# A change to a kernel

A Trainium2 kernel in Tile. Each change is traced through the code before it is run; then its result is given, and at the end why.

## The inputs

From the reference program:

~~~python
D_MODEL = 1024
BATCH = 1
SEQ = 256
DEPTH = 2
GRID_W = 64
CTX_LEN = 256
N_MIXERS = 2
N_A_LAYERS = (DEPTH + N_MIXERS - 1) // N_MIXERS
N_B_LAYERS = DEPTH // N_MIXERS
NORM_EPS = 1e-6
N_MOD = 6
CONV_W = 4
CONV_PAD = (2, 1)
LRU_WIDTH = D_MODEL
LRU_HEADS = 4
LRU_BLOCK = LRU_WIDTH // LRU_HEADS
LRU_C = 8.0
DN_QK_HEADS = 8
DN_V_HEADS = 16
DN_HEAD_K = 128
DN_HEAD_V = 128
DN_KEY_DIM = DN_QK_HEADS * DN_HEAD_K
DN_VAL_DIM = DN_V_HEADS * DN_HEAD_V
DN_CONV_DIM = 2 * DN_KEY_DIM + DN_VAL_DIM
DN_IN_DIM = DN_CONV_DIM + DN_VAL_DIM + 4 * DN_V_HEADS
DN_CHUNK = 64
D_FF = -(-8 * D_MODEL // (3 * 256)) * 256
kernel_name = 'hybrid_rglru_gdn_prefix_ctx_dit'
_drawn_inputs = setup_inputs
def setup_inputs(seed: int = 0) -> dict:
    key = jax.random.key(seed)
    ks = jax.random.split(key, 26)
    f32 = jnp.float32
    D = D_MODEL
    def nrm(k, shape, scale):
        return scale * jax.random.normal(k, shape, f32)
    lam_u = jax.random.uniform(ks[12], (N_A_LAYERS, 2, LRU_WIDTH), f32, 0.9, 0.999)
    lam_a = lam_u ** (1.0 / LRU_C)
    dt = jnp.exp(jax.random.uniform(ks[17], (N_B_LAYERS, 2, DN_V_HEADS), f32, math.log(1e-3), math.log(1e-1)))
    return {
        'x': nrm(ks[0], (BATCH, SEQ, D), 1.0),
        'c': nrm(ks[1], (BATCH, D), 1.0),
        'ctx': nrm(ks[2], (BATCH, CTX_LEN, D), 1.0),
        'c_ctx': nrm(ks[3], (D,), 1.0),
        'ada_w': nrm(ks[4], (DEPTH, D, N_MOD * D), D ** -0.5),
        'ada_b': nrm(ks[5], (DEPTH, N_MOD * D), 0.01),
        'norm_g': 1.0 + nrm(ks[6], (DEPTH, 2, D), 0.02),
        'final_norm_g': 1.0 + nrm(ks[7], (D,), 0.02),
        'rg_w_in': nrm(ks[8], (N_A_LAYERS, D, 2 * LRU_WIDTH), D ** -0.5),
        'rg_b_in': nrm(ks[9], (N_A_LAYERS, 2 * LRU_WIDTH), 0.01),
        'rg_conv_w': nrm(ks[10], (N_A_LAYERS, CONV_W, LRU_WIDTH), CONV_W ** -0.5),
        'rg_conv_b': nrm(ks[11], (N_A_LAYERS, LRU_WIDTH), 0.01),
        'rg_gate_w': nrm(ks[13], (N_A_LAYERS, 2, 2, LRU_HEADS, LRU_BLOCK, LRU_BLOCK), LRU_BLOCK ** -0.5),
        'rg_gate_b': nrm(ks[14], (N_A_LAYERS, 2, 2, LRU_WIDTH), 0.01),
        'rg_lambda': jnp.log(lam_a) - jnp.log1p(-lam_a),
        'rg_w_out': nrm(ks[15], (N_A_LAYERS, LRU_WIDTH, D), LRU_WIDTH ** -0.5),
        'rg_b_out': nrm(ks[16], (N_A_LAYERS, D), 0.01),
        'dn_w_in': nrm(ks[18], (N_B_LAYERS, D, DN_IN_DIM), D ** -0.5),
        'dn_conv_w': nrm(ks[19], (N_B_LAYERS, CONV_W, DN_CONV_DIM), CONV_W ** -0.5),
        'dn_a_log': jnp.log(jax.random.uniform(ks[20], (N_B_LAYERS, 2, DN_V_HEADS), f32, 1.0, 16.0)),
        'dn_dt_bias': dt + jnp.log(-jnp.expm1(-dt)),
        'dn_norm_w': 1.0 + nrm(ks[21], (N_B_LAYERS, DN_HEAD_V), 0.02),
        'dn_w_out': nrm(ks[22], (N_B_LAYERS, DN_VAL_DIM, D), DN_VAL_DIM ** -0.5),
        'ffn_w_gu': nrm(ks[23], (DEPTH, D, 2 * D_FF), D ** -0.5),
        'ffn_w_down': nrm(ks[24], (DEPTH, D_FF, D), D_FF ** -0.5),
    }
def setup_inputs(seed=0):
    import zlib
    import numpy as np
    out = dict(_drawn_inputs(seed))
    spreads = {}
    factors = {'norm_g': 2.731,
     'final_norm_g': 8.211,
     'rg_gate_b': 8.0,
     'rg_b_out': 40.124,
     'dn_norm_w': 26.935}
    for name, (base, spread) in spreads.items():
        noise = np.random.default_rng([zlib.crc32(name.encode()), seed]).standard_normal(out[name].shape)
        drawn = base * np.exp(spread * noise) if base else spread * noise
        out[name] = __import__('jax').numpy.asarray(drawn.astype(out[name].dtype))
    for name, factor in factors.items():
        out[name] = (out[name] * factor).astype(out[name].dtype)
    return out
~~~

## The kernel

This version passes the check below. Parts that the changes do not touch are left out, as marked.

~~~python
from contextlib import ExitStack
import numpy as np
import concourse.bass as bass
import concourse.tile as tile
from concourse import mybir
from concourse._compat import with_exitstack
F32 = mybir.dt.float32
F32R = mybir.dt.float32r
AF = mybir.ActivationFunctionType
OP = mybir.AluOpType
PSUM = bass.MemoryType.PSUM
DRAM = bass.MemoryType.DRAM
D = 1024
NK = 8
EPS = 1e-6
FF = 22
NQK = 8
# ... lines 18 to 27 left out
def hybrid_block(ctx: ExitStack, tc: tile.TileContext, I, out, dbg=None):
    nc = tc.nc
    T, V, S, G = nc.tensor, nc.vector, nc.scalar, nc.gpsimd
    dbg = dbg or {}
    def dump(name, ap):
        if name in dbg:
            nc.sync.dma_start(out=dbg[name], in_=ap)
    cp = ctx.enter_context(tc.tile_pool(name="consts", bufs=1))
    wp = ctx.enter_context(tc.tile_pool(name="weights", bufs=2))
# ... lines 37 to 43 stand in the diff
        t = tp.tile([128, 512], dt, tag=tag, bufs=bufs, name=name)
        return t[:, :cols] if cols != 512 else t
    def small(shape, name, tag=None, bufs=2):
        return cur["small"].tile(shape, F32, tag=tag or name, bufs=bufs, name=name)
    sm = cp.tile([128, SM_COLS], F32, name="sm")
    nc.sync.dma_start(out=sm, in_=I["small"])
# ... lines 50 to 53 left out
    xp = xp_cm.__enter__()
# ... lines 55 to 57 left out
    dr = ctx.enter_context(tc.tile_pool(name="dr", bufs=1, space=DRAM))
    x2d = dr.tile([128, NK, 256], F32, name="x2d")
    ident = cp.tile([128, 128], F32, name="ident")
    G.memset(ident, 0.0)
    G.affine_select(out=ident, in_=ident, pattern=[[-1, 128]], compare_op=OP.not_equal, fill=1.0, base=0,
                    channel_multiplier=1)
    ones = cp.tile([128, 128], F32, name="ones")
    G.memset(ones, 1.0)
    ncol = cp.tile([128, 1], F32, name="ncol")
    G.memset(ncol, 1.0 / (32 * D))
    nhalf = cp.tile([128, 16], F32, name="nhalf")
    G.memset(nhalf, -0.5)
    cs = cp.tile([128, NK, 32], F32, name="cs")
    G.memset(cs, 0.0)
    S.activation(cs[:, :, 0:2], P("c").rearrange("p (v k) -> p k v", v=2), AF.Silu)
    def raw_load(src, cols=1024):
        r = wp.tile([128, 1024], F32, tag="raw", bufs=NB["raw"], name="raw")
        nc.sync.dma_start(out=r[:, :cols], in_=src)
        return r
    def weight(src, cols=1024, lo_eng=None):
        r = raw_load(src, cols)
# ... lines 79 to 85 stand in the diff
        T.matmul(ps, wh, xl, start=False, stop=False)
        T.matmul(ps, wl, xh, start=False, stop=stop)
    def split(src, hi, lo, lo_eng=None):
# ... lines 89 to 95 stand in the diff
        for k in range(NK):
            r = raw_load(I["ada_w"][l, m, k])
# ... lines 98 to 103 stand in the diff
        for t in range(2):
            T.transpose(pt[:, 128 * t:128 * t + 128], ev[:, 128 * t:128 * t + 128], ident)
        b = P("ada_b")[:, (l * 6 + m) * 8:(l * 6 + m) * 8 + 8]
# ... lines 107 to 112 stand in the diff
        V.scalar_tensor_tensor(a, mods[l][:, m], 1.0,
                               P("norm_g")[:, o:o + 8].rearrange("p (k o) -> p k o", o=1).to_broadcast([128, NK, 2]),
                               OP.add, OP.mult)
        return a
    def rstd(xs, n):
        ps = bank("mm", "ps_ss")
        for k in range(NK):
            sq = tmp(n, name="sq")
# ... lines 121 to 126 left out
            T.matmul(ps[32 * g:32 * g + 32, 0:n], ones[:, 0:32], sq, start=(k < 4), stop=(k >= 4))
        s1 = tmp(n, name="s1")
        S.activation(s1, ps[:, 0:n], AF.Copy)
        nb = n // 128
        p2 = bank("mm", "ps_ms")
        for c in range(nb):
            T.matmul(p2[:, c:c + 1], s1[:, 128 * c:128 * c + 128], ncol, start=True, stop=True)
        ms = small([128, 4], "ms")
        V.tensor_scalar(ms[:, 0:nb], p2[:, 0:nb], EPS, None, OP.add)
        rs = small([128, 4], "rs")
        G.tensor_tensor(rs[:, 0:nb], ms[:, 0:nb], nhalf[:, 0:nb], OP.pow)
        dg = tmp(n, name="dg")
        V.tensor_tensor(dg.rearrange("p (c i) -> p c i", i=128),
                        ident.rearrange("p (o i) -> p o i", o=1).to_broadcast([128, nb, 128]),
                        rs[:, 0:nb].rearrange("p (c o) -> p c o", o=1).to_broadcast([128, nb, 128]), OP.mult)
        p3 = bank("mm", "ps_rs")
        T.matmul(p3[:, 0:n], ones, dg, start=True, stop=True)
        return p3
    def normed(xs, n, gn, shift, hh, hl):
        r = rstd(lambda k: [a for a, _ in xs(k)], n)
        for k in range(NK):
            xn = tmp(n, name="xn")
            h = tmp(n, name="h")
            c0 = 0
            for ap, v in xs(k):
                w = ap.shape[-1]
                V.tensor_tensor(xn[:, c0:c0 + w], ap, r[:, c0:c0 + w], OP.mult)
                S.activation(h[:, c0:c0 + w], xn[:, c0:c0 + w], AF.Identity, scale=gn[:, k, v:v + 1],
                             bias=shift[:, k, v:v + 1])
                c0 += w
            split(h, hh[:, k, 0:n], hl[:, k, 0:n])
    def both(t):
        return lambda k: [(t[:, k, 0:256], 1), (t[:, k, 256:512], 0)]
# ... lines 160 to 167 stand in the diff
        V.reciprocal(d, d)
        V.tensor_tensor(e, e, d, OP.mult)
        V.tensor_tensor(q, e, e, OP.mult)
        V.tensor_scalar(d, q, 1.0 / 19, None, OP.mult)
        for c in (17, 15, 13, 11, 9, 7, 5, 3):
            V.scalar_tensor_tensor(d, d, 1.0 / c, q, OP.add, OP.mult)
        V.scalar_tensor_tensor(d, d, 1.0, e, OP.add, OP.mult)
        V.tensor_scalar(d, d, 2.0, None, OP.mult)
        V.scalar_tensor_tensor(d, z, 0.0, d, OP.max, OP.add)
# ... lines 177 to 183 stand in the diff
    V.tensor_scalar(spm4, spl, -4.0, None, OP.mult)
    gbh = cp.tile([128, 32], F32, name="gbh")
    V.tensor_scalar(gbh, P("gate_b"), 0.5, None, OP.mult)
    hh = hp.tile([128, NK, 512], F32R, name="hh", tag="hh")
    hl = hp.tile([128, NK, 512], F32R, name="hl", tag="hl")
    normed(both(x), 512, g01, mods[0][:, 0], hh, hl)
    m0_cm = tc.tile_pool(name="mix0", bufs=2)
    m0 = m0_cm.__enter__()
    oh = m0.tile([128, NK, 512], F32R, name="oh", bufs=1)
# ... lines 193 to 198 stand in the diff
            mm3(ps[:, 0:n], wmap(wh, k), wmap(wl, k), a, b, k == 0, k == n_k - 1)
        return ps
    hx = lambda k: (hh[:, k, :], hl[:, k, :])
    U = {}
    def rg_u(h):
        for j in range(2):
            t = 2 * h + j
            ps = product(I["rg_w_in"][t], NK, hx, 512)
            up = m0.tile([128, 2, 259], F32, tag="upad", bufs=2, name="up")
            G.memset(up[:, :, 0:2], 0.0)
            G.memset(up[:, :, 258:259], 0.0)
# ... lines 210 to 214 left out
            V.tensor_scalar(u3, up[:, :, 0:256], cw[:, t:t + 1], P("conv_b")[:, t:t + 1], OP.mult, OP.add)
            for i in range(1, 4):
                V.scalar_tensor_tensor(u3, up[:, :, i:i + 256], cw[:, 8 * i + t:8 * i + t + 1], u3, OP.mult, OP.add)
# ... lines 218 to 227 left out
            S.activation(y, ps, AF.Gelu_apprx_tanh, bias=P("b_in")[:, 8 + t:9 + t])
            Y[t] = y
    H = {}
    def rg_gates(h):
# ... lines 232 to 237 stand in the diff
                for g in range(2):
                    ps = bank("mm", "ps_g")
                    for k in range(2):
                        o = (g * 2 + k) * 256 + 128 * j
                        _, uh, ul = U[2 * h + k]
                        mm3(ps, wh[:, o:o + 128], wl[:, o:o + 128], uh, ul, k == 0, k == 1)
                    pg.append(ps)
                i = d * 8 + t
                tr = tmp(name="tr")
                S.activation(tr, pg[0], AF.Tanh, scale=0.5, bias=gbh[:, (d * 2) * 8 + t:(d * 2) * 8 + t + 1])
                iu = m0.tile([128, 512], F32, tag="iu", bufs=4, name="iu")
                S.activation(iu, pg[1], AF.Tanh, scale=0.5, bias=gbh[:, (d * 2 + 1) * 8 + t:(d * 2 + 1) * 8 + t + 1])
                V.scalar_tensor_tensor(iu, iu, 1.0, U[t][0], OP.add, OP.mult)
                th = tmp(name="th")
                S.activation(th, tr, AF.Tanh, scale=sp2[:, i:i + 1], bias=sp2[:, i:i + 1])
                S.activation(tr, tr, AF.Exp, scale=spm4[:, i:i + 1], bias=spm4[:, i:i + 1])
                V.scalar_tensor_tensor(th, tr, 1.0, th, OP.add, OP.mult)
                a = m0.tile([128, 512], F32, tag="a", bufs=4, name="a")
                V.tensor_scalar(a, th, -1.0, 1.0, OP.mult, OP.add)
                nv = m0.tile([128, 512], F32, tag="nv", bufs=4, name="nv")
                V.scalar_tensor_tensor(nv, th, 2.0, th, OP.subtract, OP.mult)
                parts.append((d, t, a, nv, iu))
# ... lines 260 to 262 left out
        for d, t, a, nv, iu in parts:
            V.tensor_tensor(iu, nv, iu, OP.mult)
            s = nv
            if d == 0:
                V.tensor_tensor_scan(s, a, iu, 0.0, OP.mult, OP.add)
            else:
                V.tensor_tensor_scan(s[:, 255::-1], a[:, 255::-1], iu[:, 255::-1], 0.0, OP.mult, OP.add)
                V.tensor_tensor_scan(s[:, 511:255:-1], a[:, 511:255:-1], iu[:, 511:255:-1], s[:, 0:1],
                                     OP.mult, OP.add)
# ... lines 272 to 275 left out
    def rg_out(h):
        for j in range(2):
            t = 2 * h + j
            f, b = H[t]
# ... lines 280 to 285 stand in the diff
    rg_y(0)
    rg_out(0)
    rg_u(2)
    rg_gates(1)
    rg_y(1)
    rg_out(1)
    rg_u(3)
    rg_gates(2)
    rg_y(2)
    rg_out(2)
# ... lines 296 to 302 stand in the diff
    for t in range(NK):
        ps = product(I["rg_w_out"][t], NK, lambda k: (oh[:, k, :], ol[:, k, :]), 512)
        y = tmp(name="yo")
        for v, c0 in ((1, 0), (0, 256)):
            S.activation(y[:, c0:c0 + 256], ps[:, c0:c0 + 256], AF.Identity, scale=mods[0][:, 2, t, v:v + 1],
                         bias=gb[:, t, v:v + 1])
        V.tensor_tensor(x[:, t, :], x[:, t, :], y, OP.add)
    m0_cm.__exit__(None, None, None)
    def ffn(l, xs, n, upd, hh, hl, gn):
        normed(xs, n, gn, mods[l][:, 3], hh, hl)
        cm = tc.tile_pool(name=f"ffn{l}", bufs=1)
        fp = cm.__enter__()
        fh = fp.tile([128, FF, n], F32R, name="fh")
        fl = fp.tile([128, FF, n], F32R, name="fl")
        for j in range(FF):
# ... lines 318 to 320 left out
            sg = tmp(n, name="sg")
            S.activation(sg, pg[:, 0:n], AF.Silu)
            V.tensor_tensor(sg, sg, pu[:, 0:n], OP.mult)
            split(sg, fh[:, j, :], fl[:, j, :])
        for t in range(NK):
            ps = bank("mm", "ps_dn")
# ... lines 327 to 342 stand in the diff
        V.scalar_tensor_tensor(x[:, t, 0:256], ps[:, 0:256], mods[0][:, 5, t, 1:2], x[:, t, 0:256], OP.mult, OP.add)
# ... lines 344 to 357 stand in the diff
    normed(lambda k: [(x[:, k, 0:256], 1), (x2[:, k, :], 0)], 512, g11, mods[1][:, 0], hh, hl)
    xp_cm.__exit__(None, None, None)
    nc.sync.dma_start(out=x2d, in_=x2)
    x2_cm.__exit__(None, None, None)
    dn_cm = tc.tile_pool(name="dnet", bufs=1)
    dn = dn_cm.__enter__()
# ... lines 364 to 373 stand in the diff
        return t
    ut = [tri("ut0", None, 0.0, 1.0, 1), tri("ut1", None, 0.0, 1.0, -1)]
    cap0 = tri("cap0", None, -1e30, 0.0, 1)
    capn = tri("capn", None, 1e30, 0.0, 1)
    cap1 = tri("cap1", None, -1e30, 0.0, -1)
    ps = product(I["dn_w_in"][48], NK, hx1, 512)
    baT = tmp(name="baT")
    S.activation(baT[0:64, :], ps[0:64, :], AF.Copy)
    pt = bank("tr", "ps_ba")
# ... lines 383 to 398 stand in the diff
    ps = bank("tr", "ps_gc")
    g4 = ga.rearrange("p c (d h) -> p c d h", d=2)
    for d in range(2):
        T.matmul(ps[:, 64 * d:64 * d + 64], ut[d], g4[:, :, d, :], start=True, stop=True)
    T.matmul(ps[:, 128:256], ones, ga.rearrange("p c h -> p (c h)"), start=True, stop=True)
    gc = dn.tile([128, 4, 2, 16], F32, name="gc")
    V.tensor_copy(gc, ps[:, 0:128].rearrange("p (d c h) -> p c d h", d=2, c=4))
    egl = dn.tile([128, 4, 2, 16], F32, name="egl")
    eglc = dn.tile([128, 4, 2, 16], F32, name="eglc")
    tot = ps[:, 128:256].rearrange("p (c d h) -> p c d h", c=4, d=2)
    V.tensor_tensor(eglc, tot, gc, OP.subtract)
    S.activation(egl, tot, AF.Exp)
    S.activation(eglc, eglc, AF.Exp)
    negc = dn.tile([128, 4, 2, 16], F32, name="negc")
    S.activation(negc, gc, AF.Exp)
    V.tensor_scalar(negc, negc, -1.0, None, OP.mult)
    rows = dr.tile([128, 128], F32, name="rows")
    pt = bank("tr", "ps_gt")
    T.transpose(pt[:, 0:128], gc.rearrange("p c d h -> p (c d h)"), ident)
    gr = tmp(128, name="gr")
# ... lines 419 to 424 stand in the diff
        up = dn.tile([128, 2, 259], F32, tag="upad", bufs=2, name="up")
        G.memset(up[:, 0:ns, 0:2], 0.0)
        G.memset(up[:, 0:ns, 258:259], 0.0)
        S.activation(up[:, 0:ns, 2:258], ps[:, 0:256 * ns].rearrange("p (s t) -> p s t", s=ns), AF.Copy)
        cw = P("dconv_w")
        u = tmp(256 * ns, name="cu")
        u3 = u.rearrange("p (s t) -> p s t", s=ns)
        V.tensor_scalar(u3, up[:, 0:ns, 0:256], cw[:, tile_i:tile_i + 1], None, OP.mult)
        for i in range(1, 4):
            V.scalar_tensor_tensor(u3, up[:, 0:ns, i:i + 256], cw[:, 32 * i + tile_i:32 * i + tile_i + 1], u3,
                                   OP.mult, OP.add)
        th = tmp(256 * ns, name="cth")
        S.activation(th, u, AF.Tanh, scale=0.5)
        V.scalar_tensor_tensor(dst, th, 1.0, u, OP.add, OP.mult)
    A = {}
    GT = {}
# ... lines 441 to 464 stand in the diff
            conv_silu(ps, 16 + 2 * h + j, 2, v2)
            pt = bank("tr", "ps_vt")
            for c in range(4):
# ... lines 468 to 482 stand in the diff
    def colb(c, d, h0, n):
        return gc[:, c, d, h0:h0 + n].rearrange("p (h o) -> p h o", o=1).to_broadcast([128, n, 128])
    def stage_e(g):
        t = GT[g] = {}
        gn = t["gn"] = dn.tile([128, 32, 128], F32, tag="gn", bufs=2, name="gn")
# ... lines 488 to 508 stand in the diff
                G.tensor_tensor(e, e, colb(c, d, 4 * g, 4), OP.subtract)
                G.tensor_tensor(e, e, (cap0, capn)[d].rearrange("p (o i) -> p o i", o=1).to_broadcast([128, 4, 128]),
                                OP.add)
# ... lines 512 to 518 stand in the diff
        for q in range(2):
            a = A[2 * g + q]
            V.tensor_tensor(bt[:, :, :, 2 * q:2 * q + 2],
                            beta.rearrange("p c (d h) -> p c d h", d=2)[:, :, :, 4 * g + 2 * q:4 * g + 2 * q + 2],
                            a["rk2"].rearrange("p (c o r) -> p c o r", o=1, r=1).to_broadcast([128, 4, 2, 2]), OP.mult)
        V.tensor_scalar(nbt, bt, -1.0, None, OP.mult)
        V.tensor_tensor(wc[:, :, 0], bt[:, :, 0], eglc[:, :, 0, 4 * g:4 * g + 4], OP.mult)
# ... lines 526 to 547 stand in the diff
                        hv = 2 * q + j
                        s = sidx(c, d, hv)
                        V.scalar_tensor_tensor(gn[:, s, :], pg[:, 128 * c:128 * c + 128], nbt[:, c, d, hv:hv + 1],
                                               gn[:, s, :], OP.mult, OP.mult)
        w = dn.tile([128, 32, 32], F32, tag="lane", bufs=3, name="lw")
        for b in range(4):
            r = slice(32 * b, 32 * b + 32)
            V.transpose(w[r], gn[r, :, 32 * b:32 * b + 32].rearrange("p s f -> p f s"))
        V.memset(w.rearrange("p a b -> p (a b)")[:, 0:1024:33], 1.0)
        m = dn.tile([128, 256], F32, tag="lmul", bufs=1, name="lmul")
        for c in range(1, 31):
            n = 31 - c
            mt = m[:, 0:n * c].rearrange("p (a b) -> p a b", b=c)
            V.tensor_tensor(mt, w[:, c + 1:, c:c + 1].to_broadcast([128, n, c]),
                            w[:, c:c + 1, 0:c].to_broadcast([128, n, c]), OP.mult)
            V.tensor_tensor(w[:, c + 1:, 0:c], w[:, c + 1:, 0:c], mt, OP.add)
        dd = dn.tile([128, 32, 32], F32, tag="lane", bufs=3, name="ld")
        dt = dn.tile([128, 32, 32], F32, tag="lane", bufs=3, name="ldt")
# ... lines 566 to 568 left out
    def stage_l(g, dd, dt):
        gn = GT[g]["gn"]
        xo = dn.tile([128, 16, 64], F32, tag="xo", bufs=1, name="xo")
        G.memset(xo, 0.0)
        g5 = gn.rearrange("p (c d h) i -> p c d h i", d=2, h=4)
# ... lines 574 to 578 left out
        w1 = dn.tile([128, 32, 32], F32, tag="lane", bufs=3, name="lw1")
        for half in range(2):
            sl = range(16 * half, 16 * half + 16)
            ps = bank("tr", "ps_w1")
            for s in sl:
                o = 32 * (s - 16 * half)
                for a, b in ((0, 1), (2, 3)):
                    T.matmul(ps[R[b], o:o + 32], gn[R[a], s, R[b]], dt[R[a], s, :], start=True, stop=True)
# ... lines 587 to 596 left out
        for half in range(2):
            ps = bank("tr", "ps_z")
            for s in range(16 * half, 16 * half + 16):
                o = 32 * (s - 16 * half)
                d = (s // 4) % 2
                for a, b in ((0, 1), (2, 3)):
                    if d == 0 or a == 2:
                        T.matmul(ps[R[a], o:o + 32], w1[R[b], s, :], dd[R[b], s, :], start=True, stop=True)
                    if d == 1 or a == 0:
                        T.matmul(ps[R[b], o:o + 32], dd[R[b], s, :], w1[R[b], s, :], start=True, stop=True)
# ... lines 607 to 614 left out
        G.memset(g5[R[0], :, 1, :, R[1]], 0.0)
        G.memset(g5[R[2], :, 1, :, R[3]], 0.0)
        for d in range(2):
            w2 = dn.tile([128, 16, 64], F32, tag="lane", bufs=3, name="lw2")
            w24 = w2.rearrange("p (c h) i -> p c h i", h=4)
            for half in range(2):
                cs_ = slice(2 * half, 2 * half + 2)
                ps = bank("tr", "ps_w2")
                for i in range(8):
                    c, hv = 2 * half + i // 4, i % 4
                    s = sidx(c, d, hv)
                    rhs = xo[LO, 4 * c + hv, :] if d == 0 else gn[LO, s, 0:64]
                    T.matmul(ps[HI, 64 * i:64 * i + 64], gn[LO, s, 64:128], rhs, start=True, stop=True)
                S.activation(w24[HI, cs_], ps[HI, :].rearrange("p (c h i) -> p c h i", c=2, h=4), AF.Copy)
                ps = bank("tr", "ps_z2")
                for i in range(8):
                    c, hv = 2 * half + i // 4, i % 4
                    s = sidx(c, d, hv)
                    if d == 0:
                        T.matmul(ps[LO, 64 * i:64 * i + 64], w2[HI, 4 * c + hv, :], gn[HI, s, 64:128], start=True,
                                 stop=True)
                    else:
                        T.matmul(ps[HI, 64 * i:64 * i + 64], xo[HI, 4 * c + hv, :], w2[HI, 4 * c + hv, :], start=True,
                                 stop=True)
                if d == 0:
                    V.tensor_copy(g5[LO, cs_, 0, :, HI], ps[LO, :].rearrange("p (c h i) -> p c h i", c=2, h=4))
# ... lines 641 to 660 stand in the diff
                a = A[h]
                if i == 2:
# ... lines 663 to 669 stand in the diff
                        r = vp[:, c]
                    else:
                        r = dn.tile([128, 2, 128], F32, tag="r", bufs=2, name="r")
                        if i:
                            pk = bank("st", "ps_ks")
                            T.matmul(pk[:, 0:256], a["kT"][:, 128 * c:128 * c + 128], S0, start=True, stop=True)
                        for j, hv in enumerate(hs):
                            if i:
                                V.scalar_tensor_tensor(r[:, j], pk[:, 128 * j:128 * j + 128],
                                                       negc[:, c, d, 4 * g + hv:4 * g + hv + 1], vp[:, c, j], OP.mult,
                                                       OP.add)
                            if d:
                                S.activation(r[:, j], r[:, j] if i else vp[:, c, j], AF.Copy,
                                             scale=bt[:, c, d, hv:hv + 1])
                    py = bank("st", "ps_y")
                    for j, hv in enumerate(hs):
                        T.matmul(py[:, 128 * j:128 * j + 128], gn[:, sidx(c, d, hv), :], r[:, j], start=True, stop=True)
                    if i < 3:
                        w = dn.tile([128, 2, 128], F32, tag="w", bufs=2, name="w")
                        for j, hv in enumerate(hs):
                            S.activation(w[:, j], py[:, 128 * j:128 * j + 128], AF.Copy, scale=wc[:, c, d, hv:hv + 1])
                    if i >= 2:
                        y = dn.tile([128, 2, 128], F32, tag="yy", bufs=2, name="yy")
# ... lines 693 to 700 stand in the diff
                            S.activation(o, po3, AF.Copy)
                        else:
# ... lines 703 to 709 stand in the diff
                        else:
                            for j, hv in enumerate(hs):
                                V.scalar_tensor_tensor(S0[:, j], S0[:, j], egl[:, c, d, 4 * g + hv:4 * g + hv + 1],
                                                       pS[:, 128 * j:128 * j + 128], OP.mult, OP.add)
        for q in range(2):
            h = 2 * g + q
            o = oa[q]
            o4 = o.rearrange("p c j e -> p (c j) e")
            ss = small([128, 2, 2], "sso")
            junk = tmp(128, name="junk")
            for i in range(4):
                S.activation(junk, o4[:, i, :], AF.Square, accum_out=ss.rearrange("p c j -> p (c j)")[:, i:i + 1])
            V.scalar_tensor_tensor(ss, ss, 1.0 / 128, A[h]["eq"].rearrange("p (c o) -> p c o", o=1)
                                   .to_broadcast([128, 2, 2]), OP.mult, OP.add)
            f = small([128, 4], "fo")
            G.tensor_tensor(f, ss.rearrange("p c j -> p (c j)"), nhalf[:, 0:4], OP.pow)
            V.tensor_tensor(o4, o4, f.rearrange("p (c o) -> p c o", o=1).to_broadcast([128, 4, 128]), OP.mult)
            if h == 0:
                dump("o_h0", o4)
            pt = bank("tr", "ps_ot")
            for c in range(2):
                for j in range(2):
                    T.transpose(pt[:, 256 * j + 128 * c:256 * j + 128 * c + 128], o[:, c, j, :], ident)
            on = tmp(name="on")
            S.activation(on, pt, AF.Copy, scale=nwh)
# ... lines 735 to 770 stand in the diff
    for h in range(NQK):
        on = tmp(name="onl")
        nc.sync.dma_start(out=on, in_=spill[h].rearrange("p j t -> p (j t)"))
        zs = ZS[h].rearrange("p j t -> p (j t)")
        V.tensor_tensor(zs, zs, on, OP.mult)
        split(zs, oh[:, 2 * h:2 * h + 2, :].rearrange("p j t -> p (j t)"),
              ol[:, 2 * h:2 * h + 2, :].rearrange("p j t -> p (j t)"))
    dn_cm.__exit__(None, None, None)
    cur["small"] = tp
    x2_cm = tc.tile_pool(name="x2pool1", bufs=1)
    x2 = x2_cm.__enter__().tile([128, NK, 256], F32, name="x2b")
    nc.sync.dma_start(out=x2, in_=x2d)
    for t in range(NK):
        ps = bank("mm", "ps_wo")
        for half in range(2):
            wh, wl = weight(I["dn_w_out"][t, :, 1024 * half:1024 * half + 1024])
            for k in range(8):
                kk = 8 * half + k
                mm3(ps[:, 0:256], wh[:, 128 * k:128 * k + 128], wl[:, 128 * k:128 * k + 128], oh[:, kk, :],
                    ol[:, kk, :], kk == 0, kk == 15)
        V.scalar_tensor_tensor(x2[:, t, :], ps[:, 0:256], mods[1][:, 2, t, 0:1], x2[:, t, :], OP.mult, OP.add)
    dump("x3", x2)
    h2h = hp.tile([128, NK, 256], F32R, name="h2h", tag="hh")
    h2l = hp.tile([128, NK, 256], F32R, name="h2l", tag="hl")
    def upd1(t, ps):
        V.scalar_tensor_tensor(x2[:, t, :], ps[:, 0:256], mods[1][:, 5, t, 0:1], x2[:, t, :], OP.mult, OP.add)
    ffn(1, lambda k: [(x2[:, k, :], 0)], 256, upd1, h2h, h2l, g12)
    r = rstd(lambda k: [x2[:, k, :]], 256)
    for k in range(NK):
        o = tmp(256, name="fin")
# ... lines 801 to 803 left out
    ps_cm.__exit__(None, None, None)
def _layout(inp):
    g = lambda n: np.asarray(inp[n])
    A = np.ascontiguousarray
    fT = lambda v: v.reshape(-1, 128).T
# ... lines 809 to 813 left out
    a = {"small": A(np.concatenate(sm, axis=1))}
    def act(v):
        return A(v.T.reshape(NK, 128, -1).transpose(1, 0, 2))
    def wt(w):
        k, n = w.shape
        return A(w.reshape(k // 128, 128, n // 128, 128).transpose(2, 1, 0, 3).reshape(n // 128, 128, k))
    a["ctxT"] = act(g("ctx")[0])
    a["xT"] = act(g("x")[0])
    a["ada_w"] = A(g("ada_w").reshape(2, NK, 128, 6, 1024).transpose(0, 3, 1, 2, 4))
    a["rg_w_in"] = wt(g("rg_w_in")[0])
    a["rg_gate_w"] = A(g("rg_gate_w")[0].reshape(2, 2, 4, 2, 128, 256).transpose(2, 0, 4, 1, 3, 5).reshape(4, 2, 128, 1024))
# ... lines 825 to 830 left out
    a["dn_rows"] = A(np.concatenate([g("dn_dt_bias").reshape(1, 32), g("dn_a_log").reshape(1, 32)]))
# ... lines 832 to 845 left out
~~~

## The check

Each version is built for the chip and then run in the instruction-level simulator with its race detector on. The run must end, and the outputs must be finite and agree with the reference within bounds. A version can fail by a data race, a semaphore race, a deadlock, NaN or inf, wrong values, a read of memory that it has not written, or a refusal by the build. The simulator fills memory that was never written with NaN and refuses most reads of bytes that still belong to an earlier tile. Tile gives a tile its slot at its first write; tiles of one tag take their slots in the order in which the code first writes them, while other ready work may be reordered; a deadlock over slots is found when the kernel is built.

## Change 1, to the kernel above

~~~diff
--- before.py
+++ after.py
@@ -37,7 +37,7 @@
     hp = ctx.enter_context(tc.tile_pool(name="hpool", bufs=1))
     tp = ctx.enter_context(tc.tile_pool(name="temps", bufs=8))
     ps_cm = tc.tile_pool(name="psum0", bufs=1, space=PSUM)
-    cur = {"pool": ps_cm.__enter__(), "bufs": {"mm": 8}, "small": tp}
+    cur = {"pool": ps_cm.__enter__(), "bufs": {"mm": 8}, "small": tp, "lo": G, "bg": []}
     def bank(tag, name="ps"):
         return cur["pool"].tile([128, 512], F32, tag=tag, bufs=cur["bufs"][tag], name=name)
     def tmp(cols=512, dt=F32, name="tmp", tag="t2k", bufs=NB["t2k"]):
@@ -79,7 +79,7 @@
         hi = wp.tile([128, 1024], F32R, tag="whi", bufs=NB["whi"], name="whi")
         lo = wp.tile([128, 1024], F32R, tag="wlo", bufs=NB["wlo"], name="wlo")
         S.activation(hi[:, :cols], r[:, :cols], AF.Copy)
-        (lo_eng or V).tensor_tensor(lo[:, :cols], r[:, :cols], hi[:, :cols].bitcast(F32), OP.subtract)
+        (lo_eng or cur["lo"]).tensor_tensor(lo[:, :cols], r[:, :cols], hi[:, :cols].bitcast(F32), OP.subtract)
         return hi, lo
     def mm3(ps, wh, wl, xh, xl, start, stop):
         T.matmul(ps, wh, xh, start=start, stop=False)
@@ -89,7 +89,7 @@
         S.activation(hi, src, AF.Copy)
         (lo_eng or V).tensor_tensor(lo, src, hi.bitcast(F32), OP.subtract)
     mods = {}
-    def ada(l, m):
+    def ada_steps(l, m):
         if l not in mods:
             mods[l] = cp.tile([128, 6, NK, 2], F32, name=f"mod{l}")
         ps = bank("mm", "ps_ada")
@@ -98,6 +98,8 @@
             for g in range(4):
                 T.matmul(ps[32 * g:32 * g + 32, 0:256], cs[:, k, :], r[:, 256 * g:256 * g + 256],
                          start=(k == 0), stop=(k == NK - 1))
+            if k < NK - 1:
+                yield
         ev = tmp(256, name="ada_ev")
         S.activation(ev, ps[:, 0:256], AF.Copy)
         pt = bank("mm", "ps_adat")
@@ -107,6 +109,21 @@
         V.tensor_tensor(mods[l][:, m].rearrange("p (g t) v -> p g t v", t=2),
                         pt[:, 0:256].rearrange("p (t g c) -> p g t c", t=2, g=4)[:, :, :, 0:2],
                         b.rearrange("p (g t o) -> p g t o", t=2, o=1).to_broadcast([128, 4, 2, 2]), OP.add)
+        yield
+    def ada(l, m):
+        for _ in ada_steps(l, m):
+            pass
+    def ada_later(l, *ms):
+        cur["bg"] += [ada_steps(l, m) for m in ms]
+    def bg_step(n=1):
+        while n and cur["bg"]:
+            if next(cur["bg"][0], "end") == "end":
+                cur["bg"].pop(0)
+            else:
+                n -= 1
+    def bg_drain():
+        while cur["bg"]:
+            bg_step()
     def gain(l, which, m):
         a = cp.tile([128, NK, 2], F32, name=f"gain{l}{which}")
         o = (l * 2 + which) * 8
@@ -160,8 +177,8 @@
     ada(0, 0)
     ada(0, 1)
     g01 = gain(0, 0, 1)
-    def softplus(z, n):
-        e, d, q = tmp(n, name="sp_e"), tmp(n, name="sp_d"), tmp(n, name="sp_q")
+    def softplus(z, n, new):
+        e, d, q = new(n), new(n), new(n)
         S.activation(e, z, AF.Abs)
         S.activation(e, e, AF.Exp, scale=-1.0)
         V.tensor_scalar(d, e, 2.0, None, OP.add)
@@ -177,7 +194,7 @@
         return d
     nlam = small([128, 16], "nlam")
     V.tensor_scalar(nlam, P("lam"), -1.0, None, OP.mult)
-    spl = softplus(nlam, 16)
+    spl = softplus(nlam, 16, tmp)
     sp2 = cp.tile([128, 16], F32, name="sp2")
     V.tensor_scalar(sp2, spl, 2.0, None, OP.mult)
     spm4 = cp.tile([128, 16], F32, name="spm4")
@@ -193,6 +210,7 @@
     ol = m0.tile([128, NK, 512], F32R, name="ol", bufs=1)
     def product(src, n_k, xs, n, wmap=lambda w, k: w[:, 128 * k:128 * k + 128]):
         wh, wl = weight(src)
+        bg_step()
         ps = bank("mm", "ps_mm")
         for k in range(n_k):
             a, b = xs(k)
@@ -232,6 +250,7 @@
         parts = []
         for d in range(2):
             wh, wl = weight(I["rg_gate_w"][h, d])
+            bg_step()
             for j in range(2):
                 t = 2 * h + j
                 pg = []
@@ -280,6 +299,7 @@
             V.tensor_tensor(f, f, b, OP.add)
             V.tensor_tensor(f, f, Y[t], OP.mult)
             split(f, oh[:, t, :], ol[:, t, :])
+    ada_later(0, 2, 3, 4)
     rg_u(0)
     rg_u(1)
     rg_gates(0)
@@ -296,7 +316,7 @@
     rg_gates(3)
     rg_y(3)
     rg_out(3)
-    ada(0, 2)
+    bg_drain()
     gb = cp.tile([128, NK, 2], F32, name="gb")
     V.tensor_tensor(gb, mods[0][:, 2], P("b_out").rearrange("p (k o) -> p k o", o=1).to_broadcast([128, NK, 2]),
                     OP.mult)
@@ -327,16 +347,16 @@
             for c0 in range(0, FF, 8):
                 w = min(8, FF - c0)
                 wh, wl = weight(I["ffn_down"][l, t, :, 128 * c0:128 * (c0 + w)], 128 * w)
+                bg_step()
                 for k in range(w):
                     mm3(ps[:, 0:n], wh[:, 128 * k:128 * k + 128], wl[:, 128 * k:128 * k + 128],
                         fh[:, c0 + k, :], fl[:, c0 + k, :], c0 + k == 0, c0 + k == FF - 1)
             upd(t, ps)
         cm.__exit__(None, None, None)
     dump("x1", x.rearrange("p k t -> p (k t)"))
-    ada(0, 3)
-    ada(0, 4)
     g02 = gain(0, 1, 4)
-    ada(0, 5)
+    ada_later(0, 5)
+    ada_later(1, 0, 1)
     x2_cm = tc.tile_pool(name="x2pool", bufs=1)
     x2 = x2_cm.__enter__().tile([128, NK, 256], F32, name="x2")
     def upd0(t, ps):
@@ -344,14 +364,15 @@
         V.scalar_tensor_tensor(x2[:, t, :].rearrange("p (w r) -> p r w", r=4),
                                ps[:, 256:512].rearrange("p (r w) -> p r w", r=4), mods[0][:, 5, t, 0:1],
                                x[:, t, 256:512].rearrange("p (r w) -> p r w", r=4), OP.mult, OP.add)
+    cur["lo"] = V
     ffn(0, both(x), 512, upd0, hh, hl, g02)
+    bg_drain()
+    cur["lo"] = G
     dump("x2c", x[:, :, 0:256])
     dump("x2l", x2)
     ps_cm.__exit__(None, None, None)
     ps_cm = tc.tile_pool(name="psum1", bufs=1, space=PSUM)
-    cur["pool"], cur["bufs"] = ps_cm.__enter__(), {"mm": 2, "tr": 3, "st": 3}
-    ada(1, 0)
-    ada(1, 1)
+    cur["pool"], cur["bufs"] = ps_cm.__enter__(), {"mm": 3, "tr": 2, "st": 3}
     g11 = gain(1, 0, 1)
     hh = hp.tile([128, NK, 512], F32R, name="hh", tag="hh")
     hl = hp.tile([128, NK, 512], F32R, name="hl", tag="hl")
@@ -364,10 +385,14 @@
     cur["small"] = dn
     hx1 = lambda k: (hh[:, k, :], hl[:, k, :])
     hxl = lambda k: (hh[:, k, 256:512], hl[:, k, 256:512])
+    scratch = dn.tile([128, 32, 128], F32, tag="gn", bufs=2, name="scratch")
+    pieces = iter(range(32))
+    def piece(n):
+        return scratch[:, next(pieces), 0:n]
     phalf = dn.tile([128, 4], F32, name="phalf")
     G.memset(phalf, 0.5)
     def tri(name, keep, other, base_val, sign):
-        t = dn.tile([128, 128], F32, name=name)
+        t = piece(128) if name[:2] == "ut" else dn.tile([128, 128], F32, name=name)
         G.memset(t, base_val)
         G.affine_select(out=t, in_=t, pattern=[[sign, 128]], compare_op=OP.is_ge, fill=other, base=0,
                         channel_multiplier=-sign)
@@ -383,16 +408,16 @@
     for c in range(4):
         T.transpose(pt[:, 64 * c:64 * c + 64], baT[0:64, 128 * c:128 * c + 128], ident[0:64, 0:64])
     ba = pt[:, 0:256].rearrange("p (c s h) -> p c s h", c=4, s=2)
-    rowp = dn.tile([128, 2, 32], F32, name="rowp")
+    rowp = piece(64).rearrange("p (a b) -> p a b", a=2)
     nc.sync.dma_start(out=rowp, in_=I["dn_rows"].rearrange("(o a) b -> o a b", o=1).broadcast_to([128, 2, 32]))
     beta = dn.tile([128, 4, 32], F32, name="beta")
     S.activation(beta, ba[:, :, 0, :], AF.Tanh, scale=0.5)
     V.tensor_scalar(beta, beta, 0.5, 0.5, OP.mult, OP.add)
-    za = dn.tile([128, 4, 32], F32, name="za")
+    za = piece(128).rearrange("p (c h) -> p c h", c=4)
     bc = lambda a: a.rearrange("p (o h) -> p o h", o=1).to_broadcast([128, 4, 32])
     V.tensor_tensor(za, ba[:, :, 1, :], bc(rowp[:, 0, :]), OP.add)
-    sp = softplus(za.rearrange("p c h -> p (c h)"), 128)
-    ea = dn.tile([128, 32], F32, name="ea")
+    sp = softplus(za.rearrange("p c h -> p (c h)"), 128, piece)
+    ea = piece(32)
     S.activation(ea, rowp[:, 1, :], AF.Exp)
     ga = za
     V.scalar_tensor_tensor(ga, sp.rearrange("p (c h) -> p c h", c=4), -1.0, bc(ea), OP.mult, OP.mult)
@@ -419,6 +444,8 @@
     S.activation(gr, pt[:, 0:128], AF.Copy)
     nc.sync.dma_start(out=rows, in_=gr)
     spill = dr.tile([NQK, 128, 2, 256], F32, name="spill")
+    kspill = dr.tile([NQK, 128, 512], F32, name="kspill")
+    vspill = dr.tile([NQK, 128, 1024], F32, name="vspill")
     nwh = dn.tile([128, 1], F32, name="nwh")
     V.tensor_scalar(nwh, P("dnorm_w"), 0.5, None, OP.mult)
     def conv_silu(ps, tile_i, ns, dst):
@@ -441,24 +468,25 @@
     def stage_a(h):
         a = A[h] = {}
         ps = product(I["dn_w_in"][8 + h], NK, hx1, 512)
-        kT = a["kT"] = dn.tile([128, 512], F32, tag="kT", bufs=4, name="kT")
+        kT = a["kT"] = dn.tile([128, 512], F32, tag="kT", bufs=8, name="kT")
         conv_silu(ps, 8 + h, 2, kT)
         pt = bank("tr", "ps_kt")
         for c in range(4):
             T.transpose(pt[:, 128 * c:128 * c + 128], kT[:, 128 * c:128 * c + 128], ident)
-        k = a["k"] = dn.tile([128, 4, 128], F32, tag="k", bufs=4, name="k")
+        k = dn.tile([128, 4, 128], F32, tag="k", bufs=1, name="k")
         S.activation(k, pt.rearrange("p (c d) -> p c d", c=4), AF.Copy)
         ssk = small([128, 4], "ssk")
         junk = tmp(128, name="junk")
         for c in range(4):
             S.activation(junk, k[:, c, :], AF.Square, accum_out=ssk[:, c:c + 1])
         V.tensor_scalar(ssk, ssk, 4 * EPS, None, OP.add)
-        rk2 = a["rk2"] = small([128, 4], "rk2", bufs=4)
+        rk2 = a["rk2"] = small([128, 4], "rk2", bufs=8)
         V.reciprocal(rk2, ssk)
         nkh = small([128, 4], "nkh")
         G.tensor_tensor(nkh, ssk, phalf[:, 0:4], OP.pow)
         V.tensor_scalar(nkh, nkh, 0.5, None, OP.mult)
-        vp = a["v"] = dn.tile([128, 4, 2, 128], F32, tag="v", bufs=4, name="vp")
+        nc.sync.dma_start(out=kspill[h], in_=k.rearrange("p c d -> p (c d)"))
+        vp = dn.tile([128, 4, 2, 128], F32, tag="v", bufs=1, name="vp")
         for j in range(2):
             ps = product(I["dn_w_in"][16 + 2 * h + j], NK, hx1, 512)
             v2 = tmp(name="v2")
@@ -468,15 +496,16 @@
                 T.transpose(pt[:, 128 * c:128 * c + 128], v2[:, 128 * c:128 * c + 128], ident)
             for c in range(4):
                 S.activation(vp[:, c, j, :], pt[:, 128 * c:128 * c + 128], AF.Copy, scale=nkh[:, c:c + 1])
+        nc.sync.dma_start(out=vspill[h], in_=vp.rearrange("p c j e -> p (c j e)"))
         ps = product(I["dn_w_in"][h], NK, hxl, 256)
-        qT = a["qT"] = dn.tile([128, 256], F32, tag="qT", bufs=4, name="qT")
+        qT = a["qT"] = dn.tile([128, 256], F32, tag="qT", bufs=8, name="qT")
         conv_silu(ps, h, 1, qT)
         sq = tmp(256, name="sqq")
         S.activation(sq, qT, AF.Square)
         ps = bank("tr", "ps_ssq")
         for c in range(2):
             T.matmul(ps[:, c:c + 1], sq[:, 128 * c:128 * c + 128], ones[:, 0:1], start=True, stop=True)
-        eq = a["eq"] = small([128, 2], "eq", bufs=4)
+        eq = a["eq"] = small([128, 2], "eq", bufs=8)
         V.tensor_scalar(eq, ps[:, 0:2], 4 * EPS, 128 * EPS, OP.add, OP.mult)
     def sidx(c, d, hv):
         return (c * 2 + d) * 4 + hv
@@ -488,21 +517,6 @@
         src = rows[4 * g:4 * g + 4, :]
         nc.sync.dma_start(out=gn.rearrange("p (a h) i -> p a (h i)", h=4),
                           in_=bass.AP(tensor=src.tensor, offset=src.offset, ap=[[0, 128], [16 * 128, 8], [1, 512]]))
-        qg = t["qg"] = dn.tile([128, 2, 2, 4, 128], F32, tag="qg", bufs=1, name="qg")
-        for c in range(2):
-            for d in range(2):
-                s = sidx(2 + c, d, 0)
-                S.activation(qg[:, c, d], gn[:, s:s + 4, :], AF.Exp)
-        at = t["at"] = []
-        for q in range(2):
-            e = dn.tile([128, 2, 2, 2, 128], F32, tag="at", bufs=3, name="at")
-            at.append(e)
-            for c in range(2):
-                s = sidx(2 + c, 1, 2 * q)
-                G.tensor_tensor(e[:, 1, c], gn[:, s:s + 2, :], colb(2 + c, 1, 4 * g + 2 * q, 2), OP.subtract)
-            G.tensor_tensor(e[:, 1], e[:, 1], cap1.rearrange("p (o r i) -> p o r i", o=1, r=1)
-                            .to_broadcast([128, 2, 2, 128]), OP.add)
-            S.activation(e[:, 1], e[:, 1], AF.Exp)
         for c in range(4):
             for d in range(2):
                 e = gn[:, sidx(c, d, 0):sidx(c, d, 0) + 4, :]
@@ -512,7 +526,7 @@
                 S.activation(e, e, AF.Exp, scale=(1.0, -1.0)[d])
     def stage_n(g):
         t = GT[g]
-        gn, at, qg = t["gn"], t["at"], t["qg"]
+        gn = t["gn"]
         bt = t["bt"] = small([128, 4, 2, 4], "bt")
         nbt = small([128, 4, 2, 4], "nbt")
         wc = t["wc"] = small([128, 4, 2, 4], "wc")
@@ -526,22 +540,11 @@
         V.tensor_copy(wc[:, :, 1], eglc[:, :, 1, 4 * g:4 * g + 4])
         for q in range(2):
             a = A[2 * g + q]
-            kT, qT = a["kT"], a["qT"]
+            kT = a["kT"]
             pg = bank("tr", "ps_g")
-            pq = bank("tr", "ps_kq")
             for c in range(4):
                 T.matmul(pg[:, 128 * c:128 * c + 128], kT[:, 128 * c:128 * c + 128], kT[:, 128 * c:128 * c + 128],
                          start=True, stop=True)
-            for c in range(2):
-                T.matmul(pq[:, 128 * c:128 * c + 128], kT[:, 256 + 128 * c:384 + 128 * c],
-                         qT[:, 128 * c:128 * c + 128], start=True, stop=True)
-            for c in range(2):
-                for j in range(2):
-                    hv = 2 * q + j
-                    s = sidx(2 + c, 0, hv)
-                    V.scalar_tensor_tensor(at[q][:, 0, c, j], pq[:, 128 * c:128 * c + 128], bt[:, 2 + c, 0, hv:hv + 1],
-                                           gn[:, s, :], OP.mult, OP.mult)
-                    V.tensor_tensor(at[q][:, 1, c, j], pq[:, 128 * c:128 * c + 128], at[q][:, 1, c, j], OP.mult)
             for c in range(4):
                 for d in range(2):
                     for j in range(2):
@@ -641,20 +644,56 @@
                 else:
                     V.tensor_copy(g5[HI, cs_, 1, :, LO], ps[HI, :].rearrange("p (c h i) -> p c h i", c=2, h=4))
         G.memset(g5[LO, :, 1, :, HI], 0.0)
-    def stage_q(g):
-        qg = GT[g]["qg"]
+    def stage_p(g):
+        t = GT[g]
+        bt = t["bt"]
+        t["at"], t["qg"] = [], []
         for q in range(2):
-            qT = A[2 * g + q]["qT"]
+            a = A[2 * g + q]
+            kT, qT = a["kT"], a["qT"]
+            hv = 4 * g + 2 * q
+            qg = dn.tile([128, 2, 2, 2, 128], F32, tag="qg", bufs=2, name="qg")
+            at = dn.tile([128, 2, 2, 2, 128], F32, tag="at", bufs=2, name="at")
+            src = rows[hv:hv + 2, :]
+            nc.sync.dma_start(out=qg.rearrange("p c d h i -> p (c d) (h i)"),
+                              in_=bass.AP(tensor=src.tensor, offset=src.offset + 4 * 16 * 128,
+                                          ap=[[0, 128], [16 * 128, 4], [1, 256]]))
+            for d in range(2):
+                e = at[:, :, d]
+                G.tensor_tensor(e, qg[:, :, d], gc[:, 2:4, d, hv:hv + 2].rearrange("p c (h o) -> p c h o", o=1)
+                                .to_broadcast([128, 2, 2, 128]), OP.subtract)
+                G.tensor_tensor(e, e, (cap0, cap1)[d].rearrange("p (o r i) -> p o r i", o=1, r=1)
+                                .to_broadcast([128, 2, 2, 128]), OP.add)
+            S.activation(at, at, AF.Exp)
+            S.activation(qg, qg, AF.Exp)
+            pq = bank("tr", "ps_kq")
             for c in range(2):
-                for d in range(2):
-                    e = qg[:, c, d, 2 * q:2 * q + 2]
-                    G.tensor_tensor(e, e, qT[:, 128 * c:128 * c + 128].rearrange("p (o i) -> p o i", o=1)
-                                    .to_broadcast([128, 2, 128]), OP.mult)
+                T.matmul(pq[:, 128 * c:128 * c + 128], kT[:, 256 + 128 * c:384 + 128 * c],
+                         qT[:, 128 * c:128 * c + 128], start=True, stop=True)
+            for c in range(2):
+                kq = pq[:, 128 * c:128 * c + 128]
+                for j in range(2):
+                    V.scalar_tensor_tensor(at[:, c, 0, j], kq, bt[:, 2 + c, 0, 2 * q + j:2 * q + j + 1],
+                                           at[:, c, 0, j], OP.mult, OP.mult)
+                V.tensor_tensor(at[:, c, 1], at[:, c, 1],
+                                kq.rearrange("p (o i) -> p o i", o=1).to_broadcast([128, 2, 128]), OP.mult)
+            for c in range(2):
+                e = qg[:, c].rearrange("p d h i -> p (d h) i")
+                G.tensor_tensor(e, e, qT[:, 128 * c:128 * c + 128].rearrange("p (o i) -> p o i", o=1)
+                                .to_broadcast([128, 4, 128]), OP.mult)
+            t["at"].append(at)
+            t["qg"].append(qg)
     ORDER = ((0, 1, 2, 3), (1, 0, 3, 2))
     def stage_c(g):
         t = GT[g]
         gn, at, qg, bt, wc = t["gn"], t["at"], t["qg"], t["bt"], t["wc"]
-        st, oa = {}, {}
+        st, oa, KV = {}, {}, {}
+        for q in range(2):
+            kk = dn.tile([128, 4, 128], F32, tag="kl", bufs=2, name="kl")
+            nc.sync.dma_start(out=kk.rearrange("p c d -> p (c d)"), in_=kspill[2 * g + q])
+            vv = dn.tile([128, 4, 2, 128], F32, tag="vl", bufs=2, name="vl")
+            nc.sync.dma_start(out=vv.rearrange("p c j e -> p (c j e)"), in_=vspill[2 * g + q])
+            KV[q] = (kk, vv)
         for i in range(4):
             for q in range(2):
                 h = 2 * g + q
@@ -663,7 +702,7 @@
                     oa[q] = dn.tile([128, 2, 2, 128], F32, tag="oa", bufs=2, name="oa")
                 for d in range(2):
                     c = ORDER[d][i]
-                    vp = a["v"]
+                    vp = KV[q][1]
                     hs = [2 * q, 2 * q + 1]
                     S0 = st.get((q, d))
                     if i == 0 and d == 0:
@@ -693,8 +732,8 @@
                         S.activation(y, py[:, 0:256].rearrange("p (j e) -> p j e", j=2), AF.Copy)
                         po = bank("st", "ps_o")
                         for j, hv in enumerate(hs):
-                            T.matmul(po[:, 128 * j:128 * j + 128], qg[:, c - 2, d, hv], S0[:, j], start=True, stop=False)
-                            T.matmul(po[:, 128 * j:128 * j + 128], at[q][:, d, c - 2, j], y[:, j], start=False, stop=True)
+                            T.matmul(po[:, 128 * j:128 * j + 128], qg[q][:, c - 2, d, j], S0[:, j], start=True, stop=False)
+                            T.matmul(po[:, 128 * j:128 * j + 128], at[q][:, c - 2, d, j], y[:, j], start=False, stop=True)
                         o = oa[q][:, c - 2]
                         po3 = po[:, 0:256].rearrange("p (j e) -> p j e", j=2)
                         if i == 2:
@@ -703,7 +742,7 @@
                             V.tensor_tensor(o, po3, o, OP.add)
                     if i < 3:
                         pS = bank("st", "ps_s")
-                        T.matmul(pS[:, 0:256], a["k"][:, c, :], w, start=True, stop=True)
+                        T.matmul(pS[:, 0:256], KV[q][0][:, c, :], w, start=True, stop=True)
                         if i == 0:
                             S1 = st[q, d] = dn.tile([128, 2, 128], F32, tag="S", bufs=4, name="S")
                             S.activation(S1, pS[:, 0:256].rearrange("p (j e) -> p j e", j=2), AF.Copy)
@@ -735,36 +774,25 @@
             if "on" in dbg:
                 nc.sync.dma_start(out=dbg["on"][h], in_=on)
             nc.sync.dma_start(out=spill[h].rearrange("p j t -> p (j t)"), in_=on)
-    stage_a(0)
-    stage_a(1)
-    stage_e(0)
-    dump("kT0", A[0]["kT"])
-    dump("gc", gc.rearrange("p c d h -> p (c d h)"))
+    ada_later(1, 2, 3, 4, 5)
     for g in range(4):
-        if g < 3:
-            stage_a(2 * g + 2)
-            stage_a(2 * g + 3)
+        stage_a(2 * g)
+        stage_a(2 * g + 1)
+        stage_e(g)
         dd, dt = stage_n(g)
         stage_l(g, dd, dt)
-        if g == 0:
-            dump("TT0", GT[0]["gn"].rearrange("p s i -> p (s i)"))
-        stage_q(g)
+        stage_p(g)
         stage_c(g)
-        if g < 3:
-            stage_e(g + 1)
     ZS = {}
     for t in range(NV):
         ps = product(I["dn_w_in"][32 + t], NK, hxl, 256)
         th = tmp(256, name="zth")
         S.activation(th, ps[:, 0:256], AF.Tanh, scale=0.5)
         if t % 2 == 0:
-            tag = ("kT", "k")[(t // 2) % 2]
-            zs = ZS[t // 2] = dn.tile([128, 2, 256], F32, tag=tag, bufs=4, name="zs")
+            zs = ZS[t // 2] = dn.tile([128, 2, 256], F32, tag="kT", bufs=8, name="zs")
         V.scalar_tensor_tensor(zs[:, t % 2], th, 1.0, ps[:, 0:256], OP.add, OP.mult)
-    ada(1, 2)
-    ada(1, 3)
-    ada(1, 4)
-    ada(1, 5)
+    bg_drain()
+    cur["lo"] = V
     g12 = gain(1, 1, 4)
     oh = hp.tile([128, NV, 256], F32R, name="oh1", tag="hh")
     ol = hp.tile([128, NV, 256], F32R, name="ol1", tag="hl")
~~~

### Trace

1. Hunks in order.
- `cur` gains `"lo": G` and `"bg": []`; the subtract in `weight` moves to `cur["lo"]` (tags raw, whi, wlo).
- `ada` becomes the generator `ada_steps` with 8 yields; `ada_later`, `bg_step`, `bg_drain` are added; the "mm" tile `ps_ada` lives across yields.
- `softplus` takes an allocator.
- `bg_step()` is added in `product`, `rg_gates` and the down loop of `ffn`.
- `ada(0,2..4)` is queued before `rg_u(0)`; `ada(0,5)`, `ada(1,0)`, `ada(1,1)` are queued before `ffn(0, ...)`, with `bg_drain()` after it.
- psum1 goes to mm 3, tr 2, st 3.
- `scratch` (tag gn) backs ut0, ut1, rowp, za, the softplus temporaries and ea.
- `kspill`, `vspill` in DRAM; k, v to bufs 1; kT, qT, rk2, eq to bufs 8.
- qg and at leave `stage_e`/`stage_n` for the new `stage_p`; `stage_c` reloads kl, vl.
- The group loop is reordered; `ada_later(1, 2, 3, 4, 5)` is queued before it; zs all take tag kT.

2. GpSimd subtract. `lo`, `r` and `hi` are all SBUF tiles of `wp`, so the rule against GpSimd on PSUM is met. The output is F32R. The Trainium skill does not say whether GpSimd may write float32r; a refusal here is possible but not shown by any printed line.

3. Generator arithmetic. Each `ada_steps` yields at k = 0..6 (7 times), then once after the `V.tensor_tensor(mods[l][:, m]...)` write. So one modulation costs 8 counted steps, and its `mods` write is traced in step 8. The "end" return pops without counting.

4. First queue, `ada_later(0, 2, 3, 4)`: 24 steps. `rg_u` gives 8 products and `rg_gates` 8 steps; the body of `rg_y` is left out. `bg_drain()` stands before `gb` reads `mods[0][:, 2]`, and before `gain(0, 1, 4)` and `normed(..., mods[l][:, 3], ...)`. All three are written first. Does the held `ps_ada` exhaust 8 mm slots? It is first written at its step 1 and read by `S.activation(ev, ps...)` at step 8. Between them stand up to 7 callers; a `rg_gates` direction takes 2×2 = 4 banks. Tile hands out any free slot and the other banks release on their own readers, which do not depend on `ps_ada`. One slot is held and 7 circulate. `ps_ada` owns its bank, so no foreign `start=True` clears its bits.

5. Second queue: `[ada(0,5), ada(1,0), ada(1,1)]`, set up before `ffn(0, both(x), 512, upd0, hh, hl, g02)`. `upd0` reads `mods[0][:, 5, t, 1:2]` and `mods[0][:, 5, t, 0:1]`. The base version ran `ada(0, 5)` in full before this call. Question: is `mods[0][:, 5]` written in trace order before `upd(0, ps)`?

6. Count the steps before `upd(0, ps)`. `normed` has none. The gate/up loop over j = 0..21 produces `pg` and `pu` in lines 318 to 320, which are left out, so whether they call `product` is not visible. The down loop runs c0 = 0, 8, 16 (w = 8, 8, 6), three `bg_step()` per t.
- If the hidden lines step the queue even once per j, 22 steps pass; `ada(0,5)` is complete by j = 7 and the read is closed. At two per j, all 24 steps end by j = 11.
- If they call `weight` and `mm3` directly, only 3 steps precede `upd(0, ps)`, 6 precede t = 1, and the write comes in t = 2 (step 8). Then t = 0 and t = 1 read unwritten columns of `mods[0]`.
The printed facts: `product` is defined before `ffn` at the same level, returns an "mm" bank, and the hunks add `bg_step` at every printed direct `weight` site of layer 0. Neither branch is shown; this is the open risk.

7. `bg_drain()` after `ffn(0)` precedes `ps_cm.__exit__`, so no `ps_ada` crosses into psum1, and `mods[1][:, 0:2]` are written before `gain(1, 0, 1)`. psum1 takes 3 + 2 + 3 = 8 banks, the full count. With tr 2: `ps_ba` is last read by `za`, `ps_gc` by `egl`; `ps_gt` follows with `ps_ba` already free. With mm 3: `ps_ada` plus `ps_adat` at step 8 leave one for `ps_mm`, and `bg_step()` precedes `bank("mm", "ps_mm")`.

8. `scratch`. Pieces used: ut0, ut1, rowp, za, e, d, q, ea = 8 of 32, each at most 128 columns. `name[:2] == "ut"` leaves cap0, capn, cap1 as own tiles, which `stage_e` and `stage_p` read later. The last reads of scratch are the `ps_gc` matmuls; `gc` is a copy. gn slots: scratch, gn(0), then gn(1) takes the slot scratch frees before any `stage_e`. Every piece is written before its read (`G.memset(t, base_val)`, the rowp DMA, the `za` add).

9. `stage_p` indices. `rows` has row index c·32 + d·16 + h. Offset `4 * 16 * 128` skips (c,d) = 0..3, so the four steps of 16 rows are (2,0), (2,1), (3,0), (3,1), matching `(c d)`; `[1, 256]` covers heads hv, hv+1. Last trip g = 3, q = 1: hv = 14, last row 64 + 48 + 15 = 127, in bounds. d = 0: `exp(row − col + cap0)` equals the `stage_e` value the old code multiplied, with the same `bt[:, 2 + c, 0, 2q + j]`. d = 1 uses cap1, as the removed block did. `S.activation(at, at, AF.Exp)` reads both d halves, both written. `qg` is exponentiated after its GpSimd reads, ordered by Tile. Layout `[c, d, j]` matches `at[q][:, c - 2, d, j]` and `qg[q][:, c - 2, d, j]`. Each V instruction has one PSUM tensor input.

10. Spills. `kspill[h]` and `vspill[h]` are written in `stage_a` and read in `stage_c` for h = 2g + q; they are pool tiles like `spill`, so Tile orders the DMAs. k and v at bufs 1 release on the spill DMA. kl, vl, qg, at: two per group, bufs 2, freed in `stage_c(g)`. `bt`, `wc` come from `stage_n(g)`, before `stage_p(g)`.

11. kT tag: 8 kT tiles, all released by `stage_c(3)`; then 8 zs tiles are live together in 8 slots of 2 KiB. `ada_later(1, 2..5)` needs 32 steps; `stage_a` supplies 8 × 4 = 32, and `bg_drain()` precedes `gain(1, 1, 4)`.

12. SBUF change in dnet, KiB per partition: kT +8, qT +4, k −6, v −12, kl +4, vl +8, qg 8 → 8, at 12 → 8, small tiles moved to scratch about −2. The net is near zero. The total cannot be formed, since `NB` is left out.

13. Weighing. No printed line gives a certain fault. The riskiest new access is the read of `mods[0][:, 5, t]` in `upd0`; it is closed by `bg_step()` in `product` if lines 318 to 320 go through it, and becomes an unwritten read at t = 0 otherwise. Next in rank are a refusal of the GpSimd F32R write or of SBUF space, then a slot deadlock from the held `ps_ada`. The forecast is a pass, with moderate confidence.

Verdict before the run: it passes the check (chance of passing: 57 in 100).

### Result

The version passed the check.

## Why change 1 passed

A near version deadlocked:

~~~text
DeadlockException: Deadlock detected!
Tile up_4860 (needed by I-4861, InstMemset from kernel.py::449) is waiting for a slot of tag 'upad' of pool 'dnet' (bufs=2); all of that tag's slots are held by up_4730, up_4801.
Tile xo_6627 (needed by I-6628, InstMemset from kernel.py::571) is waiting for a slot of tag 'xo' (without tag= or offset=, a tile's tag is its name) of pool 'dnet' (bufs=1); all of that tag's slots are held by xo_5339.
Tile sp_q_4644 (needed by I-4650, InstTensorTensor from kernel.py::187) is waiting for a slot of tag 't2k' of pool 'temps' (bufs=6); all of that tag's slots are held by rowp_4635, sp_d_4643, sp_e_4642, ut0_4576, ut1_4579, za_4640.
[cut]
~~~

From that version to this one (the hunks that bear on the fault; 2 others are left out):

~~~diff
--- before.py
+++ after.py
@@ -178,6 +178,6 @@
     ada(0, 1)
     g01 = gain(0, 0, 1)
-    def softplus(z, n):
-        e, d, q = tmp(n, name="sp_e"), tmp(n, name="sp_d"), tmp(n, name="sp_q")
+    def softplus(z, n, new):
+        e, d, q = new(n), new(n), new(n)
         S.activation(e, z, AF.Abs)
         S.activation(e, e, AF.Exp, scale=-1.0)
@@ -386,8 +386,12 @@
     hx1 = lambda k: (hh[:, k, :], hl[:, k, :])
     hxl = lambda k: (hh[:, k, 256:512], hl[:, k, 256:512])
+    scratch = dn.tile([128, 32, 128], F32, tag="gn", bufs=2, name="scratch")
+    pieces = iter(range(32))
+    def piece(n):
+        return scratch[:, next(pieces), 0:n]
     phalf = dn.tile([128, 4], F32, name="phalf")
     G.memset(phalf, 0.5)
     def tri(name, keep, other, base_val, sign):
-        t = tmp(128, name=name) if name[:2] == "ut" else dn.tile([128, 128], F32, name=name)
+        t = piece(128) if name[:2] == "ut" else dn.tile([128, 128], F32, name=name)
         G.memset(t, base_val)
         G.affine_select(out=t, in_=t, pattern=[[sign, 128]], compare_op=OP.is_ge, fill=other, base=0,
@@ -405,14 +409,14 @@
         T.transpose(pt[:, 64 * c:64 * c + 64], baT[0:64, 128 * c:128 * c + 128], ident[0:64, 0:64])
     ba = pt[:, 0:256].rearrange("p (c s h) -> p c s h", c=4, s=2)
-    rowp = tmp(64, name="rowp").rearrange("p (a b) -> p a b", a=2)
+    rowp = piece(64).rearrange("p (a b) -> p a b", a=2)
     nc.sync.dma_start(out=rowp, in_=I["dn_rows"].rearrange("(o a) b -> o a b", o=1).broadcast_to([128, 2, 32]))
     beta = dn.tile([128, 4, 32], F32, name="beta")
     S.activation(beta, ba[:, :, 0, :], AF.Tanh, scale=0.5)
     V.tensor_scalar(beta, beta, 0.5, 0.5, OP.mult, OP.add)
-    za = tmp(128, name="za").rearrange("p (c h) -> p c h", c=4)
+    za = piece(128).rearrange("p (c h) -> p c h", c=4)
     bc = lambda a: a.rearrange("p (o h) -> p o h", o=1).to_broadcast([128, 4, 32])
     V.tensor_tensor(za, ba[:, :, 1, :], bc(rowp[:, 0, :]), OP.add)
-    sp = softplus(za.rearrange("p c h -> p (c h)"), 128)
-    ea = tmp(32, name="ea")
+    sp = softplus(za.rearrange("p c h -> p (c h)"), 128, piece)
+    ea = piece(32)
     S.activation(ea, rowp[:, 1, :], AF.Exp)
     ga = za
~~~

The tightest place is the group of small layer-1 tiles that are live together: `ut0`, `ut1`, `rowp`, `za` and the three `softplus` temporaries.

The near version took them all from `tmp`, tag t2k. Its message gives `bufs=6`, with the slots held by `rowp`, `sp_d`, `sp_e`, `ut0`, `ut1` and `za`, and `sp_q` waiting as the seventh. The rule comes from the message and the code: a slot frees only after the last access of its tile, and all six holders wait behind `q`.
- `e` and `d` are used again by or after `V.tensor_tensor(q, e, e, OP.mult)`.
- `za` is rewritten as `ga` from the result.
- `ut[d]` is read by the `ps_gc` matmuls, which need `ga`.
- `rowp` is read by the write of `ea`, a t2k tile first written after `q`.

The `upad` and `xo` waits are likely downstream. The build gave no program.

In the original passing kernel `ut`, `rowp`, `za` and `ea` were their own `dn` tiles, so of this group only the three `softplus` temporaries drew on t2k. This version keeps them off t2k with `return scratch[:, next(pieces), 0:n]` and `softplus(..., 128, piece)`: 8 pieces of one gn tile. The last reads of `scratch` are the `ps_gc` matmuls, which need nothing from `stage_e`, so its slot returns for the second `gn`.

The trace in hindsight. Step 8 covered the deciding lines: 8 of 32 pieces, each written before its read, with the slot freed after the `ps_gc` matmuls. It did not count the seven live tiles against t2k, the risk that the near run exposes, and step 13 did not rank it.

Steps 4, 6 and 12 rested on left-out lines (`rg_y`, the gate/up loop, `NB`). The pass settles step 6: `mods[0][:, 5]` was written before `upd0` read it, likely because the gate/up lines step the queue. It also settles that the build accepts the GpSimd F32R write of step 2 and the SBUF total; on a chip both are not run.

To carry over. When long-lived small tiles move between their own allocations and a shared rotating tag, list those live at the same point, helper temporaries included, and compare the count with the tag's `bufs`. If every holder's last access depends on the tile still waiting, the build deadlocks.
